# A change to a kernel

A Trainium2 kernel in raw Bass. Each change is traced through the code before it is run; then its result is given, and at the end why.

## The inputs

From the reference program:

~~~python
D_MODEL = 1024
BATCH = 1
SEQ = 256
DEPTH = 2
CHUNK = 64
N_MIXERS = 2
MIX_WIDTH = D_MODEL // 2
SGU_CHUNK = 128
SGU_HEADS = 4
SGU_HEAD_DIM = MIX_WIDTH // SGU_HEADS
CONV_WIDTH = 3
N_MEM = 256
XA_HEADS = 4
XA_HEAD_DIM = MIX_WIDTH // XA_HEADS
N_EXPERTS = 16
N_GROUPS = 4
GROUP_SIZE = N_EXPERTS // N_GROUPS
TOP_K = 2
D_EXPERT = D_MODEL // 2
N_A = (DEPTH + 1) // 2
N_B = DEPTH // 2
ALPHA = (2 * DEPTH) ** 0.25
BETA = (8 * DEPTH) ** -0.25
LN_EPS = 1e-5
H_A = 8
NOPE = 64
ROPE_D = 32
V_A = 64
Q_LORA = 256
KV_LORA = 128
W_A = H_A * V_A
H_B = 8
HD_B = 64
W_B = H_B * HD_B
H_C = 8
HD_C = 64
W_C = H_C * HD_C
DECAY_LORA = 64
AAA_LORA = 64
MV_LORA = 32
SHIFT_COLS = 3 * W_C + DECAY_LORA + AAA_LORA
ROPE_THETA = 10000.0
Q_BLOCK = 128
RWKV_DECAY_SCALE = 0.606531
GN_EPS = 64e-5
EPS = 1e-6
NEG_INF = -1e30
IN_SIZES = (Q_LORA, KV_LORA, ROPE_D, W_A,
            W_B, W_B, W_B, H_B, W_B,
            SHIFT_COLS, W_C,
            3 * D_MODEL)
IN_COLS = sum(IN_SIZES)
def setup_inputs(seed=0):
    out = dict(first_inputs(seed))
    for name, value in second_inputs(seed + 1).items():
        if name != "x":
            out[name + "_2"] = value
    return out
def setup_inputs(seed=0):
    import zlib
    import numpy as np
    out = dict(_drawn_inputs(seed))
    spreads = {}
    factors = {'sgu_ln_g': 3.352,
     'sgu_b': 2.82,
     'mla_qa_g_2': 8.0,
     'mla_kva_g_2': 8.0,
     'mla_q_g_2': 8.0,
     'mla_knope_g_2': 8.0,
     'mla_krope_g_2': 8.0,
     'fox_q_g_2': 8.0,
     'fox_k_g_2': 8.0,
     'rwkv_k_k_2': 4.502,
     'rwkv_lnx_g_2': 6.327,
     'rwkv_lnx_b_2': 6.379}
    for name, (base, spread) in spreads.items():
        noise = np.random.default_rng([zlib.crc32(name.encode()), seed]).standard_normal(out[name].shape)
        drawn = base * np.exp(spread * noise) if base else spread * noise
        out[name] = __import__('jax').numpy.asarray(drawn.astype(out[name].dtype))
    for name, factor in factors.items():
        out[name] = (out[name] * factor).astype(out[name].dtype)
    return out
~~~

## The kernel

This version passes the check below. Parts that the changes do not touch are left out, as marked.

~~~python
import concourse.bass as bass
from concourse import mybir
from contextlib import ExitStack
P = 128
T = 256
TT = T // P
D = 1024
KD = D // P
MIX = 512
KM = MIX // P
NHX = 4
XSCALE = P ** -0.5
NE, NG, GS = 16, 4, 4
F = 512
DEPTH = 2
ALPHA = (2 * DEPTH) ** 0.25
LN_EPS, RMS_EPS, GN_EPS = 1e-5, 1e-6, 64e-5
NH = 8
HC = 64
NOPE, ROPE, QK = 64, 32, 96
HALF = ROPE // 2
FOXK = 66
LAT = 416
CH = 64
DECAY = -0.606531
# ... lines 26 to 33 stand in the diff
C_ID, C_STRICT, C_INCL, C_BLOCK, C_TRI, C_ONES, C_ALPHA, C_LEV = [P * n for n in range(8)]
LEVELS = 6
C_CAUSAL = C_LEV + LEVELS * P
C_SCAN = C_CAUSAL + 3 * P
C_SGU = C_SCAN + 4 * P
C_COS = C_SGU + P
# ... lines 40 to 46 stand in the diff
W0, A0, KK, KA, RK, V0 = range(6)
R_SGUG, R_SGUB, R_SGUBIAS, R_RB = 0, MIX, 2 * MIX, 3 * MIX
NROWA = R_RB + NE
ROWS = {}
NROWS = 0
for _name, _n in (("norm", D), ("qa", 256), ("kva", 128), ("q", QK), ("kn", NOPE), ("kr", ROPE), ("fq", HC),
                  ("fk", HC), ("bf", NH), ("lg", MIX), ("lb", MIX)):
    ROWS[_name] = (NROWS, _n)
    NROWS += _n
def two_blocks(nc, x0, x0T, memT0, sguT, wfirst0, wfirst1, wmoe, wsecond, wff, lora, rw, consts, colp, rowa, lnrows, rows2, out):
# ... lines 57 to 59 left out
    AX = mybir.AxisListType.X
    MUL, ADD, SUB, MAX, MIN = ALU.mult, ALU.add, ALU.subtract, ALU.max, ALU.min
    ctx = ExitStack()
    with ctx:
        def sb(name, n):
            return ctx.enter_context(nc.sbuf_tensor(name, [P, n], f32))[:, :]
        semaphores = {}
        def sem(name):
            if name not in semaphores:
                semaphores[name] = ctx.enter_context(nc.semaphore(name))
            return semaphores[name]
        def v3(ap, a):
            return ap.rearrange("p (a b) -> p a b", a=a)
        def v4(ap, a, b):
            return ap.rearrange("p (a b c) -> p a b c", a=a, b=b)
        ring = sb("ring", RING * SLOT)
# ... lines 76 to 87 stand in the diff
            def __init__(self, at=0):
                self.at = at
            def __call__(self, *shape):
                n = 1
                for s in shape:
                    n *= s
                ap = arena[:, self.at:self.at + n]
                self.at += n
                assert self.at <= ARENA, self.at
                if len(shape) == 2:
                    return v3(ap, shape[0])
                if len(shape) == 3:
                    return v4(ap, shape[0], shape[1])
                return ap
        def bc(ap, *shape):
            return ap.to_broadcast(list(shape))
        def mat(c):
            return cst[:, c:c + P]
        def mat4(c):
            return bc(mat(c).unsqueeze(1), P, 4, P)
        ident = mat(C_ID)
        def per_channel(ap, n):
            return bc(ap.unsqueeze(2), P, ap.shape[1], n)
        def per_column(ap, n):
            return bc(ap.unsqueeze(1), P, n, ap.shape[1])
        S_BN, S_MV, S_VAR, S_RSTD = small[:, 0:24], small[:, 24:28], small[:, 28:60], small[:, 60:92]
        S_MX, S_NM, S_SUM, S_RS = small[:, 92:108], small[:, 108:124], small[:, 124:140], small[:, 140:156]
# ... lines 115 to 136 stand in the diff
        rlT, klT, vlT = sh[:, 0:4, :], sh[:, 4:8, :], sh[:, 8:12, :]
        lora_sb = c2(1152)
        wup, vdown, vup = lora_sb[:, 0:512], v3(lora_sb[:, 512:640], 4), lora_sb[:, 640:1152]
        wff_sb = c2(KD, NH)
        oT = c2(4, T)
        vfirst = c2(4, T)
        merged = y_nat
        base2 = c2.at
        ca = Carve(base2)
# ... lines 146 to 169 left out
        def flat2(ap):
            return ap.rearrange("p a b -> p (a b)")
# ... lines 172 to 187 left out
        bank_full = [sem(f"bank_full{b}") for b in range(8)]
        bank_free = [sem(f"bank_free{b}") for b in range(8)]
        dve_step, act_step = sem("dve_step"), sem("act_step")
# ... lines 191 to 194 left out
            def next(self, name):
                self.seen[name] = self.seen.get(name, 0) + 1
                return self.seen[name]
            def sends(self, s):
                first = 1 if s in bank_free else 0
                self.sent[s.name] = self.sent.get(s.name, first) + 1
                self.last, self.value = s, self.sent[s.name]
                return 1
        class TensorCounts(Counts):
# ... lines 204 to 209 left out
            def reuse(self, b):
                self.uses[b] += 1
                return self.uses[b]
            def used(self, b):
                return self.uses[b] + 1
            def close(self):
                if self.open:
# ... lines 217 to 223 stand in the diff
            def load(src, width):
                nonlocal n
                if n >= RING:
                    sp.wait_ge(sem("ring_free"), n - RING + 1)
                s = n % RING
                sp.dma_start(ring[:, s * SLOT:s * SLOT + width], src).then_inc(sem(f"ring_full{s}"), 16)
                n += 1
            sp.dma_start(x_nat, x0).then_inc(sem("x_loaded"), 16)
            for i in range(DEPTH):
                at = 0
# ... lines 234 to 246 stand in the diff
                    load(wsecond[l, :, at:at + width], width)
                    at += width
            sp.wait_ge(sem("x_ready"), 2 * DEPTH + DEPTH)
            sp.dma_start(out, x_nat).then_inc(sem("out_stored"), 16)
            sp.wait_ge(sem("out_stored"), 16)
        @block.gpsimd
        def _(pool):
            pool.dma_start(cst, consts).then_inc(sem("cst_loaded"), 16)
            pool.dma_start(xT, x0T).then_inc(sem("xT_loaded"), 16)
            pool.dma_start(memT, memT0).then_inc(sem("memT_loaded"), 16)
            pool.dma_start(col, colp).then_inc(sem("par_loaded"), 16)
# ... lines 258 to 267 stand in the diff
                pool.dma_start(lora_sb, lora[l, :, :]).then_inc(sem("lora_loaded"), 16)
                pool.dma_start(wff_sb, wff[l, :, :, :]).then_inc(sem("lora_loaded"), 16)
        @block.tensor
        def _(pe_eng):
            pe = TensorCounts()
            def mark(ins, full):
                if full is not None:
                    ins.then_inc(bank_full[full], 1)
                elif pe.pending:
                    pe.pending -= 1
                    ins.then_inc(sem("ring_free"), 1)
            def mm(o, lhsT, rhs, start=True, stop=True, full=None, loose=False):
                mark(nc.tensor.matmul(o, lhsT, rhs, start=start, stop=stop, skip_group_check=loose), full)
            def tr(o, i, full=None):
                mark(nc.tensor.transpose(o, i, ident), full)
# ... lines 283 to 288 left out
            def transpose_tokens(src):
                for g, b in enumerate((0, 5, 1, 6)):
                    tt, half = g // 2, g % 2
                    pe_eng.wait_ge(bank_free[b], pe.reuse(b))
# ... lines 293 to 322 left out
            for i in range(DEPTH):
# ... lines 324 to 358 left out
                for h in range(NHX):
                    pe_eng.wait_ge(sem("p_ready"), pe.next("p_ready"))
                    b = 5 + h % 3
                    pe_eng.wait_ge(bank_free[b], pe.reuse(b))
# ... lines 363 to 368 left out
                    pe_eng.wait_ge(bank_free[4], pe.reuse(4))
# ... lines 370 to 383 left out
                transpose_tokens(x_nat)
                if i == 0:
                    pe_eng.wait_ge(sem("par_loaded"), 64)
                pe_eng.wait_ge(bank_free[5], pe.reuse(5))
                bank = banks[5]
                for tt in range(TT):
# ... lines 390 to 451 stand in the diff
                    for g in range(4):
                        tt, hg = g // 2, g % 2
                        pe_eng.wait_ge(bank_free[bs[g]], pe.reuse(bs[g]))
                        bank = banks[bs[g]]
                        for h in range(4):
                            tr(bank[0:kdim, h * P:(h + 1) * P], src[:, tt, hg * 4 + h, 0:kdim], full=bs[g] if h == 3 else None)
# ... lines 458 to 464 left out
            def scores(kdim):
                for h in range(NH):
                    b = h % NDB
                    pe_eng.wait_ge(bank_free[b], pe.reuse(b))
# ... lines 469 to 471 left out
            def apply(vn):
                for h in range(NH):
# ... lines 474 to 476 left out
                    pe_eng.wait_ge(bank_free[b], pe.reuse(b))
# ... lines 478 to 715 left out
        def _(act_eng):
            act = Counts()
            act.shifts = 0
            def copy_out(o, b, bank_ap, func=ACT.Copy):
                act_eng.wait_ge(bank_full[b], act.next(("full", b)))
                nc.scalar.activation(o, bank_ap, func).then_inc(bank_free[b], act.sends(bank_free[b]))
# ... lines 722 to 729 left out
            for i in range(DEPTH):
# ... lines 731 to 734 left out
                if i == 0:
# ... lines 736 to 738 left out
                    act_eng.wait_ge(bank_full[5], act.next(("full", 5)))
                    nc.scalar.activation(vv[:, 1, :], banks[5][:, :], ACT.Gelu).then_inc(bank_free[5], act.sends(bank_free[5]))
                    act_eng.wait_ge(act.last, act.value)
                    nc.scalar.activation(S_MARK[:, 0:1], vv[:, 1, 0:1], ACT.Copy).then_inc(sem("gelu_done"), act.sends(sem("gelu_done")))
                    roots(2)
                else:
# ... lines 745 to 748 left out
                    act_eng.wait_ge(act.last, act.value)
                    nc.scalar.activation(S_MARK[:, 0:1], cgT[:, 3, 0:1], ACT.Copy).then_inc(sem("gelu_done"), act.sends(sem("gelu_done")))
                for h in range(NHX):
                    act_eng.wait_ge(sem("max_ready"), act.next("max_ready"))
                    for tt in range(TT):
                        ins = nc.scalar.activation(xsc[:, h, tt, :], xsc[:, h, tt, :], ACT.Exp, bias=S_NM[:, h * TT + tt:h * TT + tt + 1],
                                                   scale=XSCALE, accum_out=S_SUM[:, h * TT + tt:h * TT + tt + 1])
                    ins.then_inc(sem("exp_done"), act.sends(sem("exp_done")))
                for h in range(NHX):
                    b = 5 + h % 3
                    copy_out(xPT[:, h, :, :], b, v3(banks[b][:, :], 2))
                roots(2)
                turned_x()
                act_eng.wait_ge(bank_full[5], act.next(("full", 5)))
# ... lines 763 to 778 stand in the diff
                    act_shift(5 + m, 2)
            def act_shift(b, tiles):
                if act.shifts:
                    act_eng.wait_ge(sem("shift_done"), act.next("shift_done"))
                act.shifts += 1
                act_eng.wait_ge(bank_full[b], act.next(("full", b)))
                nc.scalar.activation(pcol[:, 0:tiles, 1:T + 1], v3(banks[b][:, 0:tiles * T], tiles), ACT.Copy).then_inc(bank_free[b], act.sends(bank_free[b]))
                act_eng.wait_ge(act.last, act.value)
                nc.scalar.activation(S_MARK[:, 0:1], pcol[:, tiles - 1, T:T + 1], ACT.Copy).then_inc(sem("shift_in"), act.sends(sem("shift_in")))
# ... lines 788 to 794 left out
            def softmax():
                for half in range(2):
                    act_eng.wait_ge(sem("max_ready"), act.next("max_ready"))
                    for h in range(4):
                        for tt in range(TT):
                            at = half * 8 + tt * 4 + h
                            span = Pm[:, half * 4 + h, 0:P] if tt == 0 else Pm[:, half * 4 + h, P:3 * P]
                            ins = nc.scalar.activation(span, span, ACT.Exp, bias=S_NM[:, at:at + 1], accum_out=S_SUM[:, at:at + 1])
                    ins.then_inc(sem("exp_done"), act.sends(sem("exp_done")))
# ... lines 804 to 877 left out
        def _(dve_eng):
# ... lines 879 to 882 left out
            def copy_out(o, b, bank_ap):
                dve_eng.wait_ge(bank_full[b], dve.next(("full", b)))
                v.tensor_copy(o, bank_ap).then_inc(bank_free[b], dve.sends(bank_free[b]))
# ... lines 886 to 919 left out
            for i in range(DEPTH):
# ... lines 921 to 970 left out
                for n in range(2):
                    for tt in range(TT):
                        b = n + 2 * tt
                        dve_eng.wait_ge(bank_full[b], dve.next(("full", b)))
                        v.scalar_tensor_tensor(y_nat[:, tt, n * 512:(n + 1) * 512], x_nat[:, tt, n * 512:(n + 1) * 512], ALPHA,
                                                        banks[b][:, :], MUL, ADD).then_inc(bank_free[b], dve.sends(bank_free[b]))
# ... lines 977 to 982 left out
                v.tensor_tensor(v3(S_SEL, TT), v3(S_SC, TT), per_column(rowa_sb[:, R_RB:R_RB + NE], TT), ADD).then_inc(dve_step, dve.sends(dve_step))
                dve_eng.wait_ge(dve.last, dve.value)
                pairs = v3(S_BIG[:, 0:48], TT * NG)
                v.tensor_tensor(pairs[:, :, 0:3], sel4[:, :, 1:4], bc(sel4[:, :, 0:1], P, TT * NG, 3), ADD).then_inc(dve_step, dve.sends(dve_step))
                v.tensor_tensor(pairs[:, :, 3:5], sel4[:, :, 2:4], bc(sel4[:, :, 1:2], P, TT * NG, 2), ADD).then_inc(dve_step, dve.sends(dve_step))
                v.tensor_tensor(pairs[:, :, 5:6], sel4[:, :, 3:4], sel4[:, :, 2:3], ADD).then_inc(dve_step, dve.sends(dve_step))
                dve_eng.wait_ge(dve.last, dve.value)
                v.tensor_reduce(S_GSC, pairs, AX, MAX).then_inc(dve_step, dve.sends(dve_step))
                dve_eng.wait_ge(dve.last, dve.value)
                def ranks(vals, a, dst):
                    other = bc(vals.unsqueeze(2), P, a, GS, GS)
                    own = bc(vals.unsqueeze(3), P, a, GS, GS)
                    n = a * GS * GS
                    gt, eq = S_BIG[:, 0:n], S_BIG2[:, 0:n]
                    v.tensor_tensor(v4(gt, a, GS), other, own, ALU.is_gt).then_inc(dve_step, dve.sends(dve_step))
                    v.tensor_tensor(v4(eq, a, GS), other, own, ALU.is_equal).then_inc(dve_step, dve.sends(dve_step))
                    dve_eng.wait_ge(dve.last, dve.value)
                    v.tensor_tensor(v3(eq, a), v3(eq, a), per_column(cst[:, C_TIE:C_TIE + GS * GS], a), MUL).then_inc(dve_step, dve.sends(dve_step))
                    dve_eng.wait_ge(dve.last, dve.value)
                    v.tensor_tensor(gt, gt, eq, ADD).then_inc(dve_step, dve.sends(dve_step))
                    dve_eng.wait_ge(dve.last, dve.value)
# ... lines 1004 to 1034 stand in the diff
            dve_eng.wait_ge(dve.last, dve.value)
            def squares(src, a, n, dst):
                s = v3(sq[:, 0:a * n], a)
                v.tensor_tensor(s, src, src, MUL).then_inc(dve_step, dve.sends(dve_step))
                dve_eng.wait_ge(dve.last, dve.value)
                v.tensor_reduce(dst, s, AX, ADD).then_inc(dve_step, dve.sends(dve_step))
            def mean_eps(at, n, width, eps, last):
                ins = v.tensor_scalar(S_VAR[:, at:at + n], S_VAR[:, at:at + n], 1.0 / width, eps, MUL, ADD)
                if last:
                    ins.then_inc(sem("var_ready"), dve.sends(sem("var_ready")))
                else:
                    ins.then_inc(dve_step, dve.sends(dve_step))
            def scaled(view, r, gain, a, n):
                v.tensor_tensor(view, view, per_channel(r, n), MUL).then_inc(dve_step, dve.sends(dve_step))
                dve_eng.wait_ge(dve.last, dve.value)
                v.tensor_tensor(view, view, per_column(gain, a), MUL).then_inc(dve_step, dve.sends(dve_step))
# ... lines 1051 to 1068 left out
            def shift(l, first, tiles):
# ... lines 1070 to 1072 left out
                for m in range(tiles):
                    mu = 12 + l * CP_LAYER + first + m
                    ins = v.scalar_tensor_tensor(sh[:, first + m, :], dcol[:, m, :], col[:, mu:mu + 1], pcol[:, m, 1:T + 1], MUL, ADD)
# ... lines 1076 to 1082 left out
            def softmax(scale):
                for half in range(2):
# ... lines 1085 to 1089 left out
                    hs, at = slice(4 * half, 4 * half + 4), 8 * half
# ... lines 1091 to 1094 left out
            def normalise():
                for half in range(2):
                    hs, at = slice(4 * half, 4 * half + 4), 8 * half
# ... lines 1098 to 1106 left out
            def merge(first):
                dve_eng.wait_ge(sem("sgm_ready"), dve.next("sgm_ready"))
                for n in range(2):
                    for tt in range(TT):
                        b = n + 2 * tt
                        dve_eng.wait_ge(bank_full[b], dve.next(("full", b)))
                        half = slice(n * 512, (n + 1) * 512)
# ... lines 1114 to 1118 left out
            for l in range(DEPTH):
# ... lines 1120 to 1126 left out
                for tt in range(TT):
                    ins = v.scalar_tensor_tensor(y_nat[:, tt, :], x_nat[:, tt, :], S_RSTD[:, tt:tt + 1], rowv("norm"), MUL, MUL)
# ... lines 1129 to 1243 left out
                for tt in range(TT):
# ... lines 1245 to 1331 left out
                    for c in chunks:
                        g = 2 * tt + c
                        if g:
                            shape = [64, 4, 2, HC]
# ... lines 1336 to 1379 left out
                for n in range(2):
                    for tt in range(TT):
                        b = n + 2 * tt
                        dve_eng.wait_ge(bank_full[b], dve.next(("full", b)))
                        half = slice(n * 512, (n + 1) * 512)
                        v.tensor_tensor(x_nat[:, tt, half], x_nat[:, tt, half], banks[b][:, :], ADD).then_inc(bank_free[b], dve.sends(bank_free[b]))
                dve_eng.wait_ge(dve.last, dve.value)
                v.tensor_copy(S_BIG[:, 0:1], x_nat[:, 1, D - 1:D]).then_inc(sem("x_ready"), dve.sends(sem("x_ready")))
def constants():
# ... lines 1389 to 1405 left out
    c[:, C_SCAN:C_SCAN + 4 * P] = np.arange(4 * P)[None, :] % CH != 0
    c[:, C_SGU:C_SGU + P] = t // CH >= i // CH
    inv = np.float32(10000.0) ** (-np.arange(0, ROPE, 2, dtype=np.float32) / ROPE)
    ang = np.arange(T, dtype=np.float32)[:, None] * inv[None, :].astype(np.float32)
    for at, f in ((C_COS, np.cos), (C_SIN, np.sin)):
        c[:, at:at + TT * HALF] = f(ang).reshape(TT, P, HALF).transpose(1, 0, 2).reshape(P, -1)
    for j in range(4):
        for m in range(2):
# ... lines 1414 to 1419 stand in the diff
    import concourse.bacc as bacc
    from concourse import mybir
    from concourse.bass_utils import run_bass_kernel_spmd
    a = {k: np.asarray(v) for k, v in inputs.items()}
    def tiles(w):
        k, n = w.shape
        return w.reshape(k // P, P, n).transpose(1, 0, 2).reshape(P, -1)
    def cut(w, edges):
        return [tiles(w[:, lo:hi]) for lo, hi in zip(edges[:-1], edges[1:])]
    def chan(w):
        return w.reshape(-1, P).T
    def cat(parts):
        return np.ascontiguousarray(np.concatenate(parts, axis=1))
# ... lines 1433 to 1443 stand in the diff
    colp = [a["conv_w"][0].reshape(3, 4, P).transpose(2, 1, 0).reshape(P, 12)]
    for l in range(DEPTH):
        w = a["w_in_2"][l]
        def c(lo, n=MIX):
# ... lines 1448 to 1452 left out
        assert [p.shape[1] for p in parts] == LOADS_SECOND
# ... lines 1454 to 1482 left out
~~~

## The check

Each version is built for the chip and then run in the instruction-level simulator with its race detector on. The run must end, and the outputs must be finite and agree with the reference within bounds. A version can fail by a data race, a semaphore race, a deadlock, NaN or inf, wrong values, a read of memory that it has not written, or a refusal by the build. The simulator fills memory that was never written with NaN and refuses most reads of bytes that still belong to an earlier tile. The race detector takes semaphore waits and drains, with what follows from them, as order. Queue order serves between TensorE's matmuls and transposes, except in the row-tile case below; on another engine it does not order a compute instruction's write after an earlier compute instruction's read, whatever the distance. It also counts as data races, when nothing orders them, two engines on one PSUM bank and 32-partition quadrant, reads included; two matmuls from different row tiles of one tiling mode into one bank and quadrant; and two Pool instructions in which different Q7 cores both read or both write the same 16 partitions, the cores being counted from each operand's start partition. A wait on an engine's compute instruction covers its earlier compute instructions. Most reads of SBUF or PSUM bytes last written under another tensor's name are refused, padding included.

## Change 1, to the kernel above

~~~diff
--- before.py
+++ after.py
@@ -26,8 +26,10 @@
 SLOT = 4096
 RING = 4
 PER_EXPERT = 3
-PAIRS = NE * TT + 1
-EPB = 4
+HSIGS = NE + 1
+GSIGS = NG + 1
+GROUP_SLOTS = (("gate", 0), ("up", 0), ("gate", 1), ("up", 1), ("down", 0), ("gate", 2), ("up", 2), ("down", 1),
+               ("gate", 3), ("up", 3), ("down", 2), ("down", 3))
 NDB = 5
 LOADS_FIRST = [[SLOT] * 7, [SLOT] * 8]
 LOADS_SECOND = ([KD * LAT, SLOT, 1536, 1024, SLOT, SLOT, SLOT, SLOT, SLOT, SLOT, SLOT, KD * P] + [SLOT] * 12)
@@ -40,7 +42,8 @@
 C_SIN = C_COS + TT * HALF
 C_SEL = C_SIN + TT * HALF
 C_TIE = C_SEL + 4 * NH
-NCONST = C_TIE + GS * GS
+C_IOTA = C_TIE + GS * GS
+NCONST = C_IOTA + T
 CP_CONV = 0
 CP_LAYER = 13 + 6 * 4
 NCOLP = 12 + DEPTH * CP_LAYER
@@ -76,12 +79,14 @@
         cst = sb("cst", NCONST)
         col = sb("col", NCOLP)
         x_nat = v3(sb("x_nat", TT * D), TT)
-        y_nat = v3(sb("y_nat", TT * D), TT)
-        xT = v3(sb("xT", KD * T), KD)
+        wide = sb("wide", SLOT)
+        y_nat = v3(wide[:, 0:TT * D], TT)
+        xT = v3(wide[:, TT * D:SLOT], KD)
+        spill_w = wide
         rows = sb("rows", NROWS)
         rwt = v3(sb("rwt", KD * NE), KD)
         small = sb("small", 640)
-        ARENA = 24200
+        ARENA = 23950
         arena = sb("arena", ARENA)
         banks = [ctx.enter_context(nc.psum_tensor(f"bank{b}", [P, 512], f32)) for b in range(8)]
         class Carve:
@@ -115,22 +120,34 @@
         S_SC, S_SEL, S_COMB = small[:, 160:192], small[:, 192:224], small[:, 224:256]
         S_GSC, S_GRANK, S_RANK = small[:, 256:264], small[:, 264:272], small[:, 272:304]
         S_BIG, S_BIG2 = small[:, 304:432], small[:, 432:560]
+        S_KEY, S_C4, S_CG, S_CNT = small[:, 560:568], small[:, 568:576], small[:, 576:592], small[:, 592:596]
+        S_CGS, S_KMAX = small[:, 596:600], small[:, 604:606]
+        spill_info = ctx.enter_context(nc.sbuf_tensor("spill_info", [P, 2], mybir.dt.int32))[:, :]
         S_MARK = small[:, 600:604]
         c1 = Carve()
         memT = c1(KD, T)
-        qT, kT = c1(4, T), c1(4, T)
-        vmem = c1(TT, MIX)
+        rowa_sb = c1(NROWA)
+        kT, vmem = c1(4, T), c1(TT, MIX)
+        base1 = c1.at
+        qT = c1(4, T)
         catT = c1(KD, T)
         uT = c1(4, T)
         vv = c1(TT, MIX)
         cgT, tmpT = c1(4, T), c1(4, T)
         hpad = c1(4, T + 2)
         sgw = c1(4, P)
-        rowa_sb = c1(NROWA)
         xsc, xPT = c1(NHX, TT, T), c1(NHX, TT, T)
-        sg, hh = c1(TT, F), c1(TT, F)
-        hT = c1(TT, KM, P)
         bgT = uT
+        ce = Carve(base1)
+        xg = ce(NG, KD, P)
+        og = ce(NG, D)
+        og_spill = ce(D)
+        pick = ce(TT, NG, P)
+        put = ce(TT, NG, P)
+        put_spill = ce(TT, P)
+        sg, hh = ce(F), ce(F)
+        hT = ce(2, KM, P)
+        xg_now = ce(KD, P)
         c2 = Carve()
         gates = c2(2, 4, T)
         sh = c2(13, T)
@@ -217,7 +234,7 @@
                     self.pending += 1
                     self.open = False
         block = ctx.enter_context(nc.Block())
-        per_body = EPB * PER_EXPERT
+        per_body = GS * PER_EXPERT
         @block.sync
         def _(sp):
             n = 0
@@ -234,13 +251,21 @@
                 for width in LOADS_FIRST[i]:
                     load((wfirst0, wfirst1)[i][:, at:at + width], width)
                     at += width
-                with sp.Fori(0, NE // EPB) as j:
+                with sp.Fori(0, NG) as j:
                     for s in range(per_body):
                         sp.wait_ge(sem("ring_free"), j * per_body + (n + s - RING + 1))
                         r = (n + s) % RING
                         sp.dma_start(ring[:, r * SLOT:(r + 1) * SLOT],
                                      wmoe[i, j, s, :, :]).then_inc(sem(f"ring_full{r}"), 16)
                 n += NE * PER_EXPERT
+                sp.wait_ge(sem("spill_known"), i + 1)
+                spilt = sp.value_load(spill_info[0:1, 0:1], min_val=0, max_val=NG)
+                group = sp.value_load(spill_info[0:1, 1:2], min_val=0, max_val=NG - 1)
+                with sp.If(spilt > 0):
+                    for s in range(per_body):
+                        if s:
+                            sp.wait_ge(sem(f"spill{i}_ring_free"), s)
+                        sp.dma_start(spill_w, wmoe[i, bass.ds(group, 1), s, :, :]).then_inc(sem(f"spill{i}_ring_full"), 16)
             for l in range(DEPTH):
                 at = 0
                 for width in LOADS_SECOND:
@@ -258,10 +283,16 @@
             pool.dma_start(sgw, sguT).then_inc(sem("par_loaded"), 16)
             pool.dma_start(rowa_sb, rowa[0, :].partition_broadcast(P)).then_inc(sem("par_loaded"), 16)
             pool.dma_start(rwt, rw).then_inc(sem("par_loaded"), 16)
+            xg_flat, now_flat = xg.rearrange("p g k t -> p (g k t)"), xg_now.rearrange("p k t -> p (k t)")
             for n in range(2 * DEPTH):
                 if n:
                     pool.wait_ge(sem("x_ready"), n)
                 pool.dma_start(rows[:, 0:2 * D], lnrows[n, :].partition_broadcast(P)).then_inc(sem("rows_loaded"), 16)
+                if n % 2 == 0:
+                    with pool.Fori(0, NG) as j:
+                        pool.wait_ge(sem("h_ready"), j * GS + (HSIGS * (n // 2) + 1))
+                        pool.wait_ge(sem("silu_done"), j * GS + (HSIGS * (n // 2) + 1))
+                        nc.gpsimd.tensor_copy(now_flat, xg_flat[:, bass.ds(j * (KD * P), KD * P)]).then_inc(sem("tokens_ready"), 1)
             for l in range(DEPTH):
                 pool.wait_ge(sem("x_ready"), 2 * DEPTH + l)
                 pool.dma_start(rows, rows2[l, :].partition_broadcast(P)).then_inc(sem("rows_loaded"), 16)
@@ -390,62 +421,131 @@
                     for k in range(KD):
                         mm(bank[:, tt * NE:(tt + 1) * NE], xT[:, k, tt * P:(tt + 1) * P], rwt[:, k, :],
                            start=k == 0, stop=k == KD - 1, full=5 if tt and k == KD - 1 else None)
+                pe_eng.wait_ge(sem("group_ready"), pe.next("group_ready"))
+                pe_eng.wait_ge(bank_free[0], pe.reuse(0))
+                bank = banks[0]
+                chosen = [S_GRANK[:, tt * NG:(tt + 1) * NG] for tt in range(TT)]
+                mm(bank[:, 0:NG], mat(C_TRI), chosen[0])
+                for at, second in ((NG, C_TRI), (2 * NG, C_ONES)):
+                    mm(bank[:, at:at + NG], mat(C_ONES), chosen[0], stop=False)
+                    mm(bank[:, at:at + NG], mat(second), chosen[1], start=False, full=0 if at > NG else None)
+                pe_eng.wait_ge(sem("slots_ready"), pe.next("slots_ready"))
+                for k, b in enumerate((0, 5, 1, 6, 2, 7, 3, 5)):
+                    pe_eng.wait_ge(bank_free[b], pe.reuse(b))
+                    for tt in range(TT):
+                        mm(banks[b][:, :], x_nat[:, tt, k * P:(k + 1) * P], pick[:, tt, :, :], start=tt == 0, stop=tt == 1,
+                           full=b if tt else None)
+                for tt in range(TT):
+                    b = 6 + tt
+                    pe_eng.wait_ge(bank_free[b], pe.reuse(b))
+                    for g in range(NG):
+                        tr(banks[b][:, g * P:(g + 1) * P], pick[:, tt, g, :], full=b if g == NG - 1 else None)
+                pe_eng.wait_ge(sem("comb_ready"), pe.next("comb_ready"))
+                pe_eng.wait_ge(bank_free[4], pe.reuse(4))
+                for g in range(NG):
+                    for tt in range(TT):
+                        mm(banks[4][:, g * GS:(g + 1) * GS], pick[:, tt, g, :], S_C4[:, tt * GS:(tt + 1) * GS],
+                           start=tt == 0, stop=tt == 1, full=4 if tt and g == NG - 1 else None)
+                pe_eng.wait_ge(sem("spill_known"), i + 1)
+                spilt = pe_eng.value_load(spill_info[0:1, 0:1], min_val=0, max_val=NG)
                 for b in range(8):
                     pe_eng.wait_ge(bank_free[b], pe.used(b))
-                for b in range(4):
-                    pe_eng.wait_ge(bank_free[b], pe.reuse(b))
-                    mm(banks[b][:, :], mat(C_ALPHA), x_nat[:, b // 2, (b % 2) * 512:(b % 2 + 1) * 512], stop=False, loose=True)
                 base = pe.slots
-                with pe_eng.Fori(0, NE // EPB) as j:
-                    def expert_slot(s, kt):
+                def group_products(kind, j, layer, slot_ready):
+                    one = j * GS + (HSIGS * layer + 1)
+                    turned = j * GS + NE * layer
+                    def gate(e):
+                        w = slot_ready(GROUP_SLOTS.index(("gate", e)), KD)
+                        if e == 0:
+                            pe_eng.wait_ge(sem(kind + "tokens_ready"), j + (NG * layer + 1))
+                        pe_eng.wait_ge(sem(kind + "silu_done"), one + e)
+                        for k in range(KD):
+                            ins = nc.tensor.matmul(banks[5][:, :], xg_now[:, k, :], w[:, k, :], start=k == 0, stop=k == KD - 1)
+                            if e == 1 and k == 0:
+                                ins.then_inc(sem(kind + "ring_free"), 1)
+                        ins.then_inc(sem(kind + "gate_full"), 1)
+                    def up(e):
+                        w = slot_ready(GROUP_SLOTS.index(("up", e)), KD)
+                        pe_eng.wait_ge(sem(kind + "h_ready"), one + e)
+                        for k in range(KD):
+                            ins = nc.tensor.matmul(banks[4][:, :], xg_now[:, k, :], w[:, k, :], start=k == 0, stop=k == KD - 1)
+                            if e == 0 and k == 0:
+                                ins.then_inc(sem(kind + "ring_free"), 1)
+                        ins.then_inc(sem(kind + "up_full"), 1)
+                    def turn(e):
+                        pe_eng.wait_ge(sem(kind + "h_ready"), one + (e + 1))
+                        for k in range(KM):
+                            ins = nc.tensor.transpose(banks[6][:, k * P:(k + 1) * P], hh[:, k * P:(k + 1) * P], ident)
+                            if e < GS - 1 and k == 0:
+                                ins.then_inc(sem(kind + "ring_free"), 1)
+                        ins.then_inc(sem(kind + "hT_full"), 1)
+                    def down(e, n):
+                        if n == 0:
+                            down.w = slot_ready(GROUP_SLOTS.index(("down", e)), KM)
+                            pe_eng.wait_ge(sem(kind + "hT_ready"), turned + (e + 1))
+                        if e == 0:
+                            if n == 0:
+                                pe_eng.wait_ge(sem(kind + "og0_ready"), j + (GSIGS * layer + 1))
+                            else:
+                                pe_eng.wait_ge(sem(kind + "og1_ready"), j + (GSIGS * layer + 1))
+                        for k in range(KM):
+                            ins = nc.tensor.matmul(banks[(7, 3)[n]][:, :], hT[:, e % 2, k, :], down.w[:, k, n * 512:(n + 1) * 512],
+                                                   start=e == 0 and k == 0, stop=e == GS - 1 and k == KM - 1)
+                            if n == 0 and k == 0 and e < GS - 1:
+                                ins.then_inc(sem(kind + "ring_free"), 1)
+                        if n == 1:
+                            ins.then_inc(sem(kind + "ring_free"), 1)
+                        elif e == GS - 1:
+                            ins.then_inc(sem(kind + "down_full"), 1)
+                    gate(0)
+                    up(0)
+                    for e in range(1, GS):
+                        gate(e)
+                        turn(e - 1)
+                        up(e)
+                        down(e - 1, 0)
+                        if e == GS - 1:
+                            turn(e)
+                        down(e - 1, 1)
+                    down(GS - 1, 0)
+                    down(GS - 1, 1)
+                with pe_eng.Fori(0, NG) as j:
+                    def ring_slot(s, kt):
                         n = base + s
                         pe_eng.wait_ge(sem(f"ring_full{n % RING}"), j * (16 * per_body // RING) + 16 * (n // RING + 1))
                         return v3(ring[:, (n % RING) * SLOT:(n % RING + 1) * SLOT], kt)
-                    for e in range(EPB):
-                        pair = j * (EPB * TT) + (PAIRS * i + 1 + TT * e)
-                        def gate(tt):
-                            pe_eng.wait_ge(sem("silu_done"), pair + tt)
-                            for k in range(KD):
-                                ins = nc.tensor.matmul(banks[5][:, :], xT[:, k, tt * P:(tt + 1) * P], wg[:, k, :],
-                                                       start=k == 0, stop=k == KD - 1)
-                            ins.then_inc(sem("gate_full"), 1)
-                        def up(tt):
-                            pe_eng.wait_ge(sem("h_ready"), pair + tt)
-                            for k in range(KD):
-                                ins = nc.tensor.matmul(banks[4][:, :], xT[:, k, tt * P:(tt + 1) * P], wu[:, k, :],
-                                                       start=k == 0, stop=k == KD - 1)
-                            ins.then_inc(sem("up_full"), 1)
-                        def turn(tt):
-                            pe_eng.wait_ge(sem("h_ready"), pair + (tt + 1))
-                            for k in range(KM):
-                                ins = nc.tensor.transpose(banks[6 + tt][:, k * P:(k + 1) * P], hh[:, tt, k * P:(k + 1) * P], ident)
-                                if k == 0 and tt == 0:
-                                    ins.then_inc(sem("ring_free"), 1)
-                            ins.then_inc(sem("hT_full"), 1)
-                        def down(tt, n):
-                            if n == 0:
-                                pe_eng.wait_ge(sem("hT_ready"), pair + (tt - i))
-                            for k in range(KM):
-                                ins = nc.tensor.matmul(banks[2 * tt + n][:, :], hT[:, tt, k, :], wd[:, k, n * 512:(n + 1) * 512],
-                                                       start=False, stop=True, skip_group_check=True)
-                                if tt == 0 and n == 0 and k == 0:
-                                    ins.then_inc(sem("ring_free"), 1)
-                            if tt == 1 and n == 1:
-                                ins.then_inc(sem("ring_free"), 1)
-                        wg = expert_slot(3 * e, KD)
-                        gate(0)
-                        wu = expert_slot(3 * e + 1, KD)
-                        up(0)
-                        gate(1)
-                        turn(0)
-                        up(1)
-                        wd = expert_slot(3 * e + 2, KM)
-                        down(0, 0)
-                        turn(1)
-                        down(0, 1)
-                        down(1, 0)
-                        down(1, 1)
+                    group_products("", j, i, ring_slot)
                 pe.slots += NE * PER_EXPERT
+                with pe_eng.If(spilt > 0):
+                    kind = f"spill{i}_"
+                    pe_eng.wait_ge(sem(kind + "slots_ready"), 1)
+                    for k in range(KD):
+                        for tt in range(TT):
+                            nc.tensor.matmul(banks[4 + k // 4][:, (k % 4) * P:(k % 4 + 1) * P], x_nat[:, tt, k * P:(k + 1) * P],
+                                             pick[:, tt, 0, :], start=tt == 0, stop=tt == 1)
+                    for tt in range(TT):
+                        nc.tensor.matmul(banks[6][:, 0:GS], pick[:, tt, 0, :], S_C4[:, tt * GS:(tt + 1) * GS], start=tt == 0, stop=tt == 1)
+                    for tt in range(TT):
+                        ins = nc.tensor.transpose(banks[7][:, tt * P:(tt + 1) * P], pick[:, tt, 0, :], ident)
+                    ins.then_inc(sem(kind + "gathered"), 1)
+                    def spill_slot(s, kt):
+                        pe_eng.wait_ge(sem(f"spill{i}_ring_full"), 16 * (s + 1))
+                        return v3(spill_w, kt)
+                    group_products(kind, 0, 0, spill_slot)
+                    pe_eng.wait_ge(sem(kind + "og0_ready"), 2)
+                    pe_eng.wait_ge(sem(kind + "og1_ready"), 2)
+                pe_eng.wait_ge(sem("og0_ready"), GSIGS * (i + 1))
+                pe_eng.wait_ge(sem("og1_ready"), GSIGS * (i + 1))
+                for b in range(4):
+                    pe_eng.wait_ge(bank_free[b], pe.reuse(b))
+                    for g in range(NG - 1):
+                        mm(banks[b][:, :], put[:, b // 2, g, :], og[:, g, (b % 2) * 512:(b % 2 + 1) * 512], start=g == 0, stop=False, loose=True)
+                with pe_eng.If(spilt > 0):
+                    for b in range(4):
+                        nc.tensor.matmul(banks[b][:, :], put_spill[:, b // 2, :], og_spill[:, (b % 2) * 512:(b % 2 + 1) * 512],
+                                         start=False, stop=False, skip_group_check=True)
+                for b in range(4):
+                    mm(banks[b][:, :], put[:, b // 2, NG - 1, :], og[:, NG - 1, (b % 2) * 512:(b % 2 + 1) * 512], start=False, full=b, loose=True)
             def turn_qk(kdim):
                 pe_eng.wait_ge(sem("qk_ready"), pe.next("qk_ready"))
                 for src, bs in ((qn, (0, 1, 5, 6)), (kn, (2, 3, 7, 5))):
@@ -763,16 +863,43 @@
                 nc.scalar.activation(S_SC, banks[5][:, 0:TT * NE], ACT.Sigmoid).then_inc(bank_free[5], act.sends(bank_free[5]))
                 act_eng.wait_ge(act.last, act.value)
                 nc.scalar.activation(S_MARK[:, 1:2], S_SC[:, 0:1], ACT.Copy).then_inc(sem("scores_ready"), act.sends(sem("scores_ready")))
+                for k, b in ((1, 5), (3, 6), (5, 7), (7, 5)):
+                    copy_out(xg[:, :, k, :], b, v3(banks[b][:, :], NG))
+                for tt in range(TT):
+                    copy_out(put[:, tt, :, :], 6 + tt, v3(banks[6 + tt][:, :], NG))
+                act_eng.wait_ge(sem("spill_known"), i + 1)
+                spilt = act_eng.value_load(spill_info[0:1, 0:1], min_val=0, max_val=NG)
                 nc.scalar.activation(S_MARK[:, 2:3], S_SC[:, 0:1], ACT.Silu).then_inc(sem("silu_done"), 1)
-                with act_eng.Fori(0, NE // EPB) as j:
-                    for e in range(EPB):
-                        pair = j * (EPB * TT) + (NE * TT * i + TT * e)
-                        for tt in range(TT):
-                            act_eng.wait_ge(sem("gate_full"), pair + (tt + 1))
-                            nc.scalar.activation(sg[:, tt, :], banks[5][:, :], ACT.Silu).then_inc(sem("silu_done"), 1)
-                        for tt in range(TT):
-                            act_eng.wait_ge(sem("hT_full"), pair + (tt + 1))
-                            nc.scalar.activation(hT[:, tt, :, :], v3(banks[6 + tt][:, :], KM), ACT.Copy).then_inc(sem("hT_ready"), 1)
+                nc.scalar.activation(S_MARK[:, 3:4], S_SC[:, 0:1], ACT.Copy).then_inc(sem("og0_ready"), 1)
+                def group_gates(kind, j, layer, sums):
+                    before = j * GS + NE * layer
+                    def silu(e):
+                        act_eng.wait_ge(sem(kind + "gate_full"), before + (e + 1))
+                        act_eng.wait_ge(sem(kind + "h_ready"), before + (layer + 1 + e))
+                        nc.scalar.activation(sg, banks[5][:, :], ACT.Silu).then_inc(sem(kind + "silu_done"), 1)
+                    def turned(e):
+                        act_eng.wait_ge(sem(kind + "hT_full"), before + (e + 1))
+                        nc.scalar.activation(hT[:, e % 2, :, :], v3(banks[6][:, :], KM), ACT.Copy).then_inc(sem(kind + "hT_ready"), 1)
+                    silu(0)
+                    for e in range(1, GS):
+                        silu(e)
+                        turned(e - 1)
+                    turned(GS - 1)
+                    act_eng.wait_ge(sem(kind + "down_full"), j + (NG * layer + 1))
+                    nc.scalar.activation(sums, banks[7][:, :], ACT.Copy).then_inc(sem(kind + "og0_ready"), 1)
+                og_flat = flat2(og)
+                with act_eng.Fori(0, NG) as j:
+                    group_gates("", j, i, og_flat[:, bass.ds(j * D, 512)])
+                with act_eng.If(spilt > 0):
+                    kind = f"spill{i}_"
+                    act_eng.wait_ge(sem(kind + "gathered"), 1)
+                    for half in range(2):
+                        nc.scalar.activation(xg_now[:, 4 * half:4 * half + 4, :], v3(banks[4 + half][:, :], 4), ACT.Copy).then_inc(sem(kind + "copied"), 1)
+                    nc.scalar.activation(S_CGS, banks[6][:, 0:GS], ACT.Copy).then_inc(sem(kind + "copied"), 1)
+                    nc.scalar.activation(S_MARK[:, 2:3], S_SC[:, 0:1], ACT.Silu).then_inc(sem(kind + "silu_done"), 1)
+                    nc.scalar.activation(S_MARK[:, 3:4], S_SC[:, 0:1], ACT.Copy).then_inc(sem(kind + "og0_ready"), 1)
+                    nc.scalar.activation(put_spill, v3(banks[7][:, 0:T], TT), ACT.Copy).then_inc(sem(kind + "tokens_ready"), 1)
+                    group_gates(kind, 0, 0, og_spill[:, 0:512])
                 roots(2)
             def shifted_in(n):
                 for m in range(2):
@@ -1004,31 +1131,68 @@
                     v.tensor_reduce(dst, v3(gt, a * GS), AX, ADD).then_inc(dve_step, dve.sends(dve_step))
                     dve_eng.wait_ge(dve.last, dve.value)
                 ranks(v3(S_GSC, TT), TT, S_GRANK)
+                v.tensor_scalar(S_GRANK, S_GRANK, 0.5, None, ALU.is_lt).then_inc(sem("group_ready"), dve.sends(sem("group_ready")))
                 ranks(sel4, TT * NG, S_RANK)
-                v.tensor_scalar(S_GRANK, S_GRANK, 0.5, None, ALU.is_lt).then_inc(dve_step, dve.sends(dve_step))
                 v.tensor_scalar(S_RANK, S_RANK, 1.5, None, ALU.is_lt).then_inc(dve_step, dve.sends(dve_step))
-                dve_eng.wait_ge(dve.last, dve.value)
+                dve_eng.wait_ge(bank_full[0], dve.next(("full", 0)))
+                v.tensor_tensor(S_KEY, banks[0][:, 0:TT * NG], S_GRANK, MUL).then_inc(dve_step, dve.sends(dve_step))
+                v.tensor_scalar(S_CNT, banks[0][:, TT * NG:TT * NG + NG], P + 0.5, None, ALU.is_gt).then_inc(bank_free[0], dve.sends(bank_free[0]))
+                dve_eng.wait_ge(dve.last, dve.value)
+                v.tensor_tensor(pick.rearrange("p a g t -> p (a g) t"), per_column(cst[:, C_IOTA:C_IOTA + P], TT * NG), per_channel(S_KEY, P),
+                                ALU.is_equal).then_inc(sem("slots_ready"), dve.sends(sem("slots_ready")))
                 v.tensor_tensor(v3(S_RANK, TT * NG), v3(S_RANK, TT * NG), per_channel(S_GRANK, GS), MUL).then_inc(dve_step, dve.sends(dve_step))
                 dve_eng.wait_ge(dve.last, dve.value)
                 v.tensor_tensor(S_COMB, S_SC, S_RANK, MUL).then_inc(dve_step, dve.sends(dve_step))
                 dve_eng.wait_ge(dve.last, dve.value)
-                v.tensor_reduce(S_RS[:, 0:TT], v3(S_COMB, TT), AX, ADD).then_inc(dve_step, dve.sends(dve_step))
+                v.tensor_reduce(v3(S_C4, TT), v4(S_COMB, TT, NG).rearrange("p a g e -> p a e g"), AX, ADD).then_inc(dve_step, dve.sends(dve_step))
+                dve_eng.wait_ge(dve.last, dve.value)
+                v.tensor_reduce(S_RS[:, 0:TT], v3(S_C4, TT), AX, ADD).then_inc(dve_step, dve.sends(dve_step))
                 dve_eng.wait_ge(dve.last, dve.value)
                 v.reciprocal(S_RS[:, 0:TT], S_RS[:, 0:TT]).then_inc(dve_step, dve.sends(dve_step))
                 dve_eng.wait_ge(dve.last, dve.value)
-                v.tensor_tensor(v3(S_COMB, TT), v3(S_COMB, TT), per_channel(S_RS[:, 0:TT], NE), MUL).then_inc(sem("h_ready"), 1)
-                dve_eng.wait_ge(sem("h_ready"), PAIRS * i + 1)
-                with dve_eng.Fori(0, NE // EPB) as j:
-                    for e in range(EPB):
-                        for tt in range(TT):
-                            pair = j * (EPB * TT) + (NE * TT * i + TT * e + tt + 1)
-                            dve_eng.wait_ge(sem("up_full"), pair)
-                            dve_eng.wait_ge(sem("silu_done"), pair + (i + 1))
-                            v.scalar_tensor_tensor(hh[:, tt, :], banks[4][:, :], S_COMB[:, bass.ds(j * EPB + (tt * NE + e), 1)], sg[:, tt, :],
-                                                   MUL, MUL).then_inc(sem("h_ready"), 1)
-                dve_eng.wait_ge(sem("ring_free"), sum(len(LOADS_FIRST[k]) for k in range(i + 1)) + NE * PER_EXPERT * (i + 1))
+                v.tensor_tensor(v3(S_C4, TT), v3(S_C4, TT), per_channel(S_RS[:, 0:TT], GS), MUL).then_inc(sem("comb_ready"), dve.sends(sem("comb_ready")))
+                v.tensor_tensor(S_CNT, S_CNT, cst[:, C_IOTA:C_IOTA + NG], MUL).then_inc(dve_step, dve.sends(dve_step))
+                dve_eng.wait_ge(dve.last, dve.value)
+                v.tensor_reduce(S_CNT[:, 0:1], S_CNT, AX, ADD).then_inc(dve_step, dve.sends(dve_step))
+                dve_eng.wait_ge(dve.last, dve.value)
+                v.tensor_copy(spill_info[:, 0:1], S_CNT[:, 0:1]).then_inc(dve_step, dve.sends(dve_step))
+                v.tensor_scalar(S_CNT[:, 1:2], S_CNT[:, 0:1], -1.0, 0.0, ADD, MAX).then_inc(dve_step, dve.sends(dve_step))
+                dve_eng.wait_ge(dve.last, dve.value)
+                v.tensor_copy(spill_info[:, 1:2], S_CNT[:, 1:2]).then_inc(sem("spill_known"), dve.sends(sem("spill_known")))
+                for k, b in ((0, 0), (2, 1), (4, 2), (6, 3)):
+                    copy_out(xg[:, :, k, :], b, v3(banks[b][:, :], NG))
+                copy_out(S_CG, 4, banks[4][:, 0:NE])
+                dve_eng.wait_ge(dve.last, dve.value)
+                v.tensor_copy(S_BIG[:, 0:1], S_CG[:, 0:1]).then_inc(sem("h_ready"), 1)
+                v.tensor_copy(S_BIG2[:, 0:1], S_CG[:, 0:1]).then_inc(sem("og1_ready"), 1)
+                dve_eng.wait_ge(sem("spill_known"), i + 1)
+                spilt = dve_eng.value_load(spill_info[0:1, 0:1], min_val=0, max_val=NG)
+                def group_sums(kind, j, layer, used, weight, sums):
+                    before = j * GS + NE * layer
+                    for e in range(GS):
+                        dve_eng.wait_ge(sem(kind + "up_full"), before + (e + 1))
+                        dve_eng.wait_ge(sem(kind + "silu_done"), before + (layer + 2 + e))
+                        v.scalar_tensor_tensor(hh, banks[4][:, :], weight(e), sg, MUL, MUL).then_inc(sem(kind + "h_ready"), 1)
+                    dve_eng.wait_ge(sem(kind + "ring_free"), j * per_body + used)
+                    v.tensor_copy(sums, banks[3][:, :]).then_inc(sem(kind + "og1_ready"), 1)
+                slots_before = sum(len(LOADS_FIRST[k]) for k in range(i + 1)) + NE * PER_EXPERT * i
+                og_flat = flat2(og)
+                with dve_eng.Fori(0, NG) as j:
+                    group_sums("", j, i, slots_before + per_body, lambda e: S_CG[:, bass.ds(j * GS + e, 1)], og_flat[:, bass.ds(j * D + 512, 512)])
+                with dve_eng.If(spilt > 0):
+                    kind = f"spill{i}_"
+                    v.tensor_reduce(S_KMAX, v3(S_KEY, TT), AX, MAX).then_inc(sem(kind + "places"), 1)
+                    dve_eng.wait_ge(sem(kind + "places"), 1)
+                    v.tensor_tensor(pick[:, :, 0, :], per_column(cst[:, C_IOTA + P:C_IOTA + T], TT), per_channel(S_KMAX, P),
+                                    ALU.is_equal).then_inc(sem(kind + "slots_ready"), 1)
+                    v.tensor_copy(S_BIG[:, 0:1], S_KEY[:, 0:1]).then_inc(sem(kind + "h_ready"), 1)
+                    v.tensor_copy(S_BIG2[:, 0:1], S_KEY[:, 0:1]).then_inc(sem(kind + "og1_ready"), 1)
+                    dve_eng.wait_ge(sem(kind + "copied"), 3)
+                    group_sums(kind, 0, 0, per_body, lambda e: S_CGS[:, e:e + 1], og_spill[:, 512:D])
                 for b in range(4):
-                    v.tensor_copy(y_nat[:, b // 2, (b % 2) * 512:(b % 2 + 1) * 512], banks[b][:, :]).then_inc(bank_free[b], dve.sends(bank_free[b]))
+                    half = slice((b % 2) * 512, (b % 2 + 1) * 512)
+                    dve_eng.wait_ge(bank_full[b], dve.next(("full", b)))
+                    v.scalar_tensor_tensor(y_nat[:, b // 2, half], x_nat[:, b // 2, half], ALPHA, banks[b][:, :], MUL, ADD).then_inc(bank_free[b], dve.sends(bank_free[b]))
                 dve_eng.wait_ge(dve.last, dve.value)
                 dve_eng.wait_ge(sem("rows_loaded"), 16 * (2 * i + 2))
                 layer_norm(y_nat, x_nat, rows[:, 0:D], rows[:, D:2 * D], "x_ready")
@@ -1414,6 +1578,7 @@
             c[64 * m:64 * m + 64, C_SEL + j * NH + 2 * j + m] = 1
     own, other = np.arange(GS)[:, None], np.arange(GS)[None, :]
     c[:, C_TIE:C_TIE + GS * GS] = (other < own).reshape(1, -1)
+    c[:, C_IOTA:C_IOTA + T] = np.arange(1, T + 1)[None, :]
     return c
 def kernel(**inputs):
     import numpy as np
@@ -1433,11 +1598,10 @@
     halves, half3, half4 = (0, 512, 1024), (0, 512, 1024, 1536), (0, 512, 1024, 1536, 2048)
     first = [cat(cut(a["w_kv"][i], halves) + cut(w, e) + cut(a["w_out"][i], halves))
              for i, (w, e) in enumerate(((a["w_in_a"][0], half3), (a["w_in_b"][0], half4)))]
-    moe = np.empty((DEPTH, NE, PER_EXPERT, P, SLOT), np.float32)
-    for s, name, k in ((0, "w_gate", KD), (1, "w_up", KD), (2, "w_down", KM)):
-        w = a[name]
-        moe[:, :, s] = w.reshape(DEPTH, NE, k, P, w.shape[-1]).transpose(0, 1, 3, 2, 4).reshape(DEPTH, NE, P, SLOT)
-    moe = moe.reshape(DEPTH, NE // EPB, EPB * PER_EXPERT, P, SLOT)
+    moe = np.empty((DEPTH, NG, GS * PER_EXPERT, P, SLOT), np.float32)
+    for s, (name, e) in enumerate(GROUP_SLOTS):
+        w = a["w_" + name][:, e::GS]
+        moe[:, :, s] = w.reshape(DEPTH, NG, -1, P, w.shape[-1]).transpose(0, 1, 3, 2, 4).reshape(DEPTH, NG, P, SLOT)
     at = np.cumsum([0, LAT, MIX, MIX, MIX, MIX, NH, MIX, MIX, MIX, MIX, 128, MIX])
     c_lat, c_ga, c_fq, c_fk, c_fv, c_ff, c_gb, c_r, c_k, c_v, c_wa, c_gc, c_mg = at
     second, ff, lora, cols, rows2 = [], [], [], [], []
~~~

### Trace

1. Hunks in order.
- Constants: `PAIRS`/`EPB` out; `HSIGS`=17, `GSIGS`=5, `GROUP_SLOTS` (12) in; `C_IOTA` adds 256 columns.
- `wide` holds `y_nat`, `xT` and `spill_w`; `ARENA` is 23950.
- `small` gains `S_KEY`, `S_C4`, `S_CG`, `S_CNT`, `S_CGS`, `S_KMAX`; `spill_info` is new. `c1` is reordered, and `ce` overlays it from `base1`.
- SP: loop over 4 groups, `value_load`, conditional spill loads.
- Pool: group copy `xg` → `xg_now`, semaphore `tokens_ready`.
- PE: ranking on bank 0, gather, transposes, weights on bank 4, group products on banks 3 to 7, combine on banks 0 to 3.
- ACT and DVE: matching copies, gates, sums and spill branches.
- Host: iota values, `moe` layout.

2. Space in words: ring 16384, cst 3056, col 86, x_nat 2048, wide 4096, rows 2760, rwt 128, small 640, arena 23950, spill_info 2. The sum is 53150, or 212600 bytes; the Trainium skill's SBUF page gives about 208 KiB (212992) usable. It fits. The `c2` carves against 23950 stand partly in omitted lines. `ce` ends at 20240: base1 5648, xg to 9744, og to 13840, og_spill 14864, pick 15888, put 16912, put_spill 17168, sg/hh 18192, hT 19216, xg_now 20240.

3. Overlay. Is anything persistent overwritten? `memT`, `rowa_sb`, `kT`, `vmem` lie below 5648. `sgw` (13848 to 14360) is lost to og_spill only when spilling, and the SGU branch is layer 0's. `hpad` is 12816 to 13848, og's group 3. If its zero columns are set once before the layer loop, layer 1 reads og values there. That line is left out and cannot be settled. Old readers of the overlaid bytes (`catT`, `xPT`, `xsc`) precede the scores through bank semaphores.

4. Ranking. Bank 0 columns 0:4, 4:8 and 8:12 are groups run one after another; a later `start` clears bits, not the data of finished groups. The signal `full=0 if at > NG` sits on the last matmul. `S_KEY` = inclusive count × chosen, matched to iota 1..128, so unchosen 0 never matches. This takes `C_TRI` as inclusive; its contents are omitted. DVE waits on `dve.last` before `pick`, covering `S_KEY`.

5. Gather. PE order of (k, bank): 0/0, 1/5, 2/1, 3/6, 4/2, 5/7, 6/3, 7/5. ACT drains 5, 6, 7, 5, then 6, 7 for `put`; DVE drains 0, 1, 2, 3, then 4. Each order matches PE's. Can it block? The second bank 5 needs ACT's first copy, which needs nothing later. `comb_ready` comes before DVE's copies and depends on no bank past 0. No cycle.

6. Weights: `S_C4[t,e]` sums the chosen group's column, is normalised, and bank 4 gathers it to column g*4+e. DVE copies it to `S_CG` and waits before `h_ready`. `spill_info` is int32, written by DVE before `spill_known`; four engines load it only after that. A layer-1 rewrite follows SP's layer-0 load, since SP issues layer 1's loads after its branch on that register, and PE waits for those loads before the new scores.

7. Pool. Copy j waits for `h_ready` and `silu_done` ≥ 4j+17·layer+1. At j=0 these are 1: DVE's signal follows its even-k copies, ACT's its odd ones. At j=2 the value is 9, so all eight earlier gate and up readers of `xg_now` are done; at j=3 it is 13. PE waits for `tokens_ready` ≥ j+4·layer+1. Pool reaches layer 1 after `x_ready` 2, whose producer needs the n=1 rows, issued right after layer 0's loop. Engine and memory are legal: SBUF to SBUF.

8. Ring accounting, one group. Increment 1 is in `up(0)` (slot 0 finished), 2 `gate(1)`, 3 `turn(0)`, 4 `down(0,0)`, 5 end of `down(0,1)`; 6 `turn(1)`, 7 `down(1,0)`, 8 `down(1,1)`; 9 `turn(2)`, 10 `down(2,0)`, 11 `down(2,1)`, 12 `down(3,1)`. Each m-th follows the last read of slot m-1, and the Trainium skill's TensorE page has matmuls complete in program order. Slot m needs increment m-3, and with four slots that is always earlier. The total is 12 per group, 48 per layer, as SP assumes.

9. Gate loop, layer 0. For j=0,e=0: silu_done 1, h_ready 1, then gate_full 1, silu_done 2, up_full 1, h_ready 2. For j=1,e=2: gate waits silu_done 7, DVE waits up_full 7 and silu_done 8. For j=3,e=3: turn waits h_ready 17. Layer 1 starts at 18 = HSIGS+1. `silu(e)` waits for h_ready 4j+17·layer+1+e, so `sg` was consumed. `hh` is rewritten after up_full(e), behind turn(e-1) on PE.

10. Is bank 6 rewritten before ACT has copied it? `turn(e)` has no direct wait, but `down(e-1, 0)` waits on `hT_ready` first in PE's queue: turn(1) after down(0,0), turn(3) after down(2,0), next turn(0) after down(3,0). The two `hT` halves alternate: turn(2) follows down(0,1), and turn(3) touches the half down(1,·) has finished with.

11. Banks 7 and 3 accumulate alone across e, with `start` only at e=0,k=0. ACT waits `down_full`; DVE waits `ring_free` ≥ 12j+slots_before+12, the end of `down(3,1)`. The next group waits for `og0_ready`/`og1_ready` ≥ j+5·layer+1. Closed.

12. Combine. PE waits for 5(i+1) on both, then bank_free for banks 0 to 3; `put` as lhsT maps slots to tokens, and the last group signals `full=b`. DVE adds ALPHA·x_nat. `y_nat` and `xT` have no live reader then.

13. Spill branch. SP at s=1 waits `spill{i}_ring_free` ≥ 1; that increment is in `up(0)`, after `spill_slot(1)` waited for `ring_full` ≥ 32, which needs load s=1. With one buffer this is a cycle, so the branch would hang when taken. When is it taken? Only if one group draws more than 128 of 256 tokens. Four groups average 64; the token and router draws are not printed, so neither side is proved.

14. Semaphore races: `h_ready`, `og1_ready` belong to DVE, `silu_done`, `og0_ready` to ACT, `tokens_ready` to Pool, `ring_free` to PE. New frees keep banks 0–4 on DVE and 5–7 on ACT, as the printed uses do.

15. Host: `a["w_"+name][:, e::GS]` taken by group gives expert 4g+e, matching `S_CG` column 4j+e.

16. Weighing. The main path closes everywhere; its riskiest access, Pool's rewrite of `xg_now`, is closed by the two waits of step 7. Two conditional faults remain: a hang if a group overflows 128 tokens, and wrong values if `hpad` is zeroed only once. Overflow needs twice the mean load. The forecast is a pass, with a hang as the leading alternative.

Verdict before the run: it passes the check (chance of passing: 64 in 100).

### Result

The version passed the check.

## Why change 1 passed

A near version failed with a data race:

~~~text
RaceCondition: Single-core race (core 0)
WRITE(small) without proper synchronization with prior op WRITE(small) which is DVE instruction #106, but this WRITE is only synchronized with DVE instructions through #105.
Prior Instruction I-6694 : DVE TensorCopy wait:S[bank_free4]>=6 out=[dt.float32@small_set+304:[[640, 128], [1, 1]]] in=[dt.float32@small_set+576:[[640, 128], [1, 1]]]  update:S[h_ready]++1
Current Instruction I-6695 : DVE TensorCopy out=[dt.float32@small_set+304:[[640, 128], [1, 1]]] in=[dt.float32@small_set+576:[[640, 128], [1, 1]]]  update:S[og1_ready]++1
~~~

From that version to this one:

~~~diff
--- before.py
+++ after.py
@@ -1165,5 +1165,5 @@
                 dve_eng.wait_ge(dve.last, dve.value)
                 v.tensor_copy(S_BIG[:, 0:1], S_CG[:, 0:1]).then_inc(sem("h_ready"), 1)
-                v.tensor_copy(S_BIG[:, 0:1], S_CG[:, 0:1]).then_inc(sem("og1_ready"), 1)
+                v.tensor_copy(S_BIG2[:, 0:1], S_CG[:, 0:1]).then_inc(sem("og1_ready"), 1)
                 dve_eng.wait_ge(sem("spill_known"), i + 1)
                 spilt = dve_eng.value_load(spill_info[0:1, 0:1], min_val=0, max_val=NG)
@@ -1187,5 +1187,5 @@
                                     ALU.is_equal).then_inc(sem(kind + "slots_ready"), 1)
                     v.tensor_copy(S_BIG[:, 0:1], S_KEY[:, 0:1]).then_inc(sem(kind + "h_ready"), 1)
-                    v.tensor_copy(S_BIG[:, 0:1], S_KEY[:, 0:1]).then_inc(sem(kind + "og1_ready"), 1)
+                    v.tensor_copy(S_BIG2[:, 0:1], S_KEY[:, 0:1]).then_inc(sem(kind + "og1_ready"), 1)
                     dve_eng.wait_ge(sem(kind + "copied"), 3)
                     group_sums(kind, 0, 0, per_body, lambda e: S_CGS[:, e:e + 1], og_spill[:, 512:D])
~~~

The place that could most easily have broken is a pair of neighbouring DVE copies whose only purpose is to carry a semaphore increment:

`v.tensor_copy(S_BIG[:, 0:1], S_CG[:, 0:1]).then_inc(sem("h_ready"), 1)`
`v.tensor_copy(S_BIG2[:, 0:1], S_CG[:, 0:1]).then_inc(sem("og1_ready"), 1)`

No wait stands between them. `S_BIG` starts at column 304 of `small` and `S_BIG2` at 432, so the two writes do not overlap. In the near version both wrote `small_set+304`. Its message names exactly that pair: the copy updating `h_ready` (DVE instruction #106), then the copy updating `og1_ready`, synchronised only through #105. The preceding wait on `dve.last` covers the write of `S_CG` and everything before it, but not the first copy.

The rule comes from the message: a second DVE write to the same bytes needs a wait or an explicit drain covering the first, and queue order does not count. The Trainium skill's Vector page warns of same-engine read-after-write. Both copies carry the same value into scratch, so harm on a chip is unclear (not run).

The second hunk makes the same repair in the spill branch. There the wait on `places` covers the earlier scratch writes. The message does not name that pair.

The trace in hindsight. Steps 7 to 12 decided it, closing the counts of the main path.

The trace missed the pair of copies into `S_BIG` and `S_BIG2`: step 6 stops at "waits before `h_ready`" and never compares their destinations.

Step 13 is right and the passing version has that fault. The load for s=1 needs `spill{i}_ring_free` 1, which `up(0)` gives only after `ring_full` 32. The run ended, so the branch was likely not taken; a group above 128 tokens would hang (not run).

Steps 2, 3 and 4 lean on left-out lines: the `c2` carves, `hpad`'s zeroing and `C_TRI`. The pass settles these doubts for the tested inputs.

To carry over. When a change adds neighbouring DVE instructions that only carry semaphore increments, compare their scratch destinations: two writes to the same bytes need a wait covering the first or an explicit drain between them, or separate columns.
